# A change to a kernel

A Trainium2 kernel in Tile for eight cores. Each change is traced through the code before it is run; then its result is given, and at the end why.

## The inputs

From the reference program:

~~~python
D_MODEL = 2048
BATCH = 1
SEQ = 256
DEPTH = 1
HEAD_DIM = 128
A_GROUPS = 4
A_WIDTH = A_GROUPS * HEAD_DIM
CHUNK = 128
B_HEADS = 4
DILATED_PAIRS = ((128, 1), (512, 4), (2048, 16))
C_HEADS = 8
C_KV_HEADS = 2
C_GROUP = C_HEADS // C_KV_HEADS
CMP_LEN = 32
CMP_STRIDE = 16
SEL_LEN = 64
SEL_TOP = 16
WIN_LEN = 512
NSA_QBLOCK = 64
BAND_BLOCK = 128
MIX_WIDTH = A_WIDTH + (B_HEADS + C_HEADS) * HEAD_DIM
IN_SPLITS = (2 * A_WIDTH,
             3 * B_HEADS * HEAD_DIM,
             C_HEADS * HEAD_DIM,
             2 * C_KV_HEADS * HEAD_DIM,
             2 * C_KV_HEADS * HEAD_DIM,
             2 * C_KV_HEADS * HEAD_DIM,
             3 * C_HEADS)
IN_WIDTH = sum(IN_SPLITS)
N_MEM = 256
X_HEADS = 4
X_WIDTH = X_HEADS * HEAD_DIM
D_FF = 4 * D_MODEL
EPS = 1e-6
NEG_INF = -1e30
kernel_name = 'hybrid_gmlp_dilated_nsa_decoder'
_drawn_inputs = setup_float32
def setup_float32(seed: int = 0) -> dict:
    key = jax.random.key(0)
    ks = jax.random.split(key, 24)
    f32 = jnp.float32
    def normal(k, shape, scale):
        return jax.random.normal(k, shape, f32) * scale
    def gain(k, shape):
        return 1.0 + normal(k, shape, 0.02)
    L = DEPTH
    return {
        'x': normal(ks[0], (BATCH, SEQ, D_MODEL), 1.0),
        'mem': normal(ks[1], (BATCH, N_MEM, D_MODEL), 1.0),
        'norm_mix': gain(ks[2], (L, D_MODEL)),
        'w_in': normal(ks[3], (L, D_MODEL, IN_WIDTH), D_MODEL ** -0.5),
        'gmlp_ln_g': gain(ks[4], (L, A_WIDTH)),
        'gmlp_ln_b': normal(ks[5], (L, A_WIDTH), 0.02),
        'gmlp_w_s': normal(ks[6], (L, A_GROUPS, CHUNK, CHUNK), CHUNK ** -0.5),
        'gmlp_b_s': gain(ks[7], (L, A_GROUPS, CHUNK)),
        'cmp_pos': normal(ks[8], (L, CMP_LEN, HEAD_DIM), 0.02),
        'cmp_k_w1': normal(ks[9], (L, CMP_LEN * HEAD_DIM, HEAD_DIM), (CMP_LEN * HEAD_DIM) ** -0.5),
        'cmp_k_w2': normal(ks[10], (L, HEAD_DIM, HEAD_DIM), HEAD_DIM ** -0.5),
        'cmp_v_w1': normal(ks[11], (L, CMP_LEN * HEAD_DIM, HEAD_DIM), (CMP_LEN * HEAD_DIM) ** -0.5),
        'cmp_v_w2': normal(ks[12], (L, HEAD_DIM, HEAD_DIM), HEAD_DIM ** -0.5),
        'w_out': normal(ks[13], (L, MIX_WIDTH, D_MODEL), 0.5 * MIX_WIDTH ** -0.5),
        'norm_xattn': gain(ks[14], (L, D_MODEL)),
        'norm_mem': gain(ks[15], (L, D_MODEL)),
        'xattn_wq': normal(ks[16], (L, D_MODEL, X_WIDTH), D_MODEL ** -0.5),
        'xattn_wkv': normal(ks[17], (L, D_MODEL, 2 * X_WIDTH), D_MODEL ** -0.5),
        'xattn_wo': normal(ks[18], (L, X_WIDTH, D_MODEL), 0.5 * X_WIDTH ** -0.5),
        'norm_mlp': gain(ks[19], (L, D_MODEL)),
        'w_up': normal(ks[20], (L, D_MODEL, D_FF), D_MODEL ** -0.5),
        'w_down': normal(ks[21], (L, D_FF, D_MODEL), 0.5 * D_FF ** -0.5),
        'final_norm': gain(ks[22], (D_MODEL,)),
    }
def setup_float32(seed=0):
    import zlib
    import numpy as np
    out = dict(_drawn_inputs(seed))
    spreads = {}
    factors = {'norm_mix': 8.0,
     'gmlp_ln_g': 8.0,
     'gmlp_ln_b': 8.0,
     'gmlp_b_s': 8.0,
     'cmp_pos': 29.976,
     'norm_xattn': 8.0,
     'norm_mem': 8.0,
     'norm_mlp': 17.63,
     'final_norm': 8.076}
    for name, (base, spread) in spreads.items():
        noise = np.random.default_rng([zlib.crc32(name.encode()), seed]).standard_normal(out[name].shape)
        drawn = base * np.exp(spread * noise) if base else spread * noise
        out[name] = jnp.asarray(drawn.astype(out[name].dtype))
    for name, factor in factors.items():
        out[name] = (out[name] * factor).astype(out[name].dtype)
    return out
def setup_inputs():
    return {k: jnp.asarray(v).astype(jnp.bfloat16) for k, v in setup_float32(0).items()}
~~~

## The kernel

This version passes the check below. Parts that the changes do not touch are left out, as marked.

~~~python
import math
from concourse import mybir
import concourse.bass as bass
BF = mybir.dt.bfloat16
FH = mybir.dt.float16
F32 = mybir.dt.float32
I32 = mybir.dt.int32
AF = mybir.ActivationFunctionType
OP = mybir.AluOpType
AX = mybir.AxisListType
G8 = [list(range(8))]
EPS = 1e-6
NEG = -1e30
SC = 128 ** -0.5
def input_shard_spec():
    c = ("core_a", "core_b", "hbm")
    return {
        "mem": (None, "core_a", None),
        "xattn_wkv": (None, None, ("core_b", "hbm")),
        "w_out": (None, None, c),
        "w_up": (None, None, c),
        "w_down": (None, c, None),
# ... lines 23 to 32 left out
def kernel(tc, ins, outs):
    nc = tc.nc
    V, A, P, T, S = nc.vector, nc.scalar, nc.gpsimd, nc.tensor, nc.sync
    out = outs[0]
    def dep(inst, on):
        tc.add_manual_dep(
            inst.ins, on.ins.name,
            mybir.DependencyInfo(mybir.DependencyClass.Sync, mybir.DependencyReason.DATA),
            reason="pace",
        )
    def mm(o, l, r, start, stop, **k):
        return T.matmul(o, lhsT=l, rhs=r, start=start, stop=stop, **k)
    pid = S.partition_id()
    pidv = V.partition_id()
    E = mybir.EngineType
    def bnd(e, lo, hi):
        return nc.s_assert_within(e, lo, hi, skip_runtime_bounds_check_because="a function of the core index, in range for 0..7")
    from contextlib import ExitStack
    with ExitStack() as st:
        cst = st.enter_context(tc.sbuf_pool(name="cst", bufs=1))
        wk = st.enter_context(tc.sbuf_pool(name="wk", bufs=2))
        ps = st.enter_context(tc.psum_pool(name="ps", bufs=2))
# ... lines 55 to 57 left out
        s1p = s1.__enter__()
        def T_(shape, dt, name, pool=None, **k):
            return (pool or cst).tile(shape, dt, name=name, **k)
        def acc(shape, dt=F32, name="acc"):
            return ps.tile(shape, dt, name=name, tag="acc", bufs=4)
        def tp(shape, dt=F32, name="tp"):
            return ps.tile(shape, dt, name=name, tag="tp", bufs=2)
        x_sb = T_([128, 2, 2048], BF, "x_sb", s1p, tag="x_sb")
# ... lines 66 to 69 left out
        A.dma_start(out=rows[:], in_=ins["norm_mix"][0].rearrange("(k p) -> k p", p=128))
# ... lines 71 to 82 left out
        onb = T_([128, 128], BF, "onb")
        P.memset(onb[:], 1.0)
        idf = T_([128, 128], F32, "idf")
# ... lines 86 to 116 left out
        Nall = T_([128, 8, 256], FH, "Nall")
        Qall = T_([128, 8, 64], FH, "Qall")
        HPall = T_([128, 8, 60], F32, "HPall")
        KVm = T_([128, 8, 256], FH, "KVm")
        mixA = T_([128, 8, 256], FH, "mixA")
        mixC = T_([128, 8, 256], FH, "mixC")
        QP = T_([128, 8, 128], F32, "QP")
        SSr = T_([1, 8, 32], F32, "SSr")
        OA = T_([128, 8, 128], FH, "OA")
        X2R = T_([128, 2, 256], F32, "X2R")
        X2a = [T_([128, 8, 256], BF, f"X2a{i}") for i in range(2)]
        PR = [T_([128, 8, 256], BF, f"PR{i}") for i in range(2)]
        recv = [KTall, Nall, Qall, HPall, KVm, mixA, mixC, QP, SSr, OA, X2R, *X2a, *PR]
        cc = st.enter_context(tc.collective(replica_groups=G8, shared_outs=[t[:] for t in recv], sems=len(recv) + 2))
        nsem = [0]
        def send(dst, src, **pat):
            s = cc.sems[nsem[0]]
            nsem[0] += 1
            inc = cc.remote_dma_broadcast_einops(dst[:], src, remote_sem=s, **pat)
            cc.wait_inc(s, inc, acquire=[dst[:]])
        AG = dict(repeat="R p f -> S p R f")
# ... lines 138 to 140 left out
        bsb = T_([128, 64], BF, "bsb")
        gf8 = T_([8, 256], BF, "gf8")
        P.dma_start(out=rows2[8:12, :], in_=ins["cmp_pos"][0])
        P.dma_start(out=rows2[0:4, :], in_=ins["gmlp_ln_g"][0].rearrange("(k p) -> k p", p=128))
        P.dma_start(out=rows2[4:8, :], in_=ins["gmlp_ln_b"][0].rearrange("(k p) -> k p", p=128))
        P.dma_start(out=rows2[12:28, :], in_=ins["norm_mem"][0].rearrange("(k p) -> k p", p=128))
        P.dma_start(out=rows2[28:30, :], in_=ins["norm_xattn"][0].rearrange("(k p) -> k p", p=128))
        P.dma_start(out=rows2[30:32, :], in_=ins["norm_mlp"][0].rearrange("(k p) -> k p", p=128))
        P.dma_start(out=wsr[:], in_=ins["gmlp_w_s"][0].rearrange("g t s -> (g t) s"))
        P.dma_start(out=bsb[:], in_=ins["gmlp_b_s"][0].flatten().partition_broadcast(128))
        P.dma_start(out=gf8[:], in_=ins["final_norm"].rearrange("(f n) -> f n", f=8))
        def warm(n):
            pw = ps.tile([128, 512], F32, name="warm", tag="po", bufs=2)
            for i in range(n):
                mm(pw[:, 0:128], onb[:], onb[:], True, True)
        warm(36)
        def ln_exp(o, l, i, scale):
            A.activation(l, i, AF.Ln, bias=eps[:], scale=scale)
            A.activation(o, l, AF.Exp, scale=-0.5)
        rsl = T_([128, 8], F32, "rsl")
        ss = T_([128, 8], F32, "ss")
        junk = [T_([128, 1024], BF, f"junk{i}", s1p) for i in range(2)]
        def sq_V(src, col):
            V.scalar_tensor_tensor(junk[0][:, 0:1024], src, 1.0, src, OP.mult, OP.mult, accum_out=ss[:, col:col + 1])
        def sq_A(src, col, n=1024):
            o = junk[1][:] if n == 1024 else mT[:].rearrange("p a b -> p (a b)")
            A.activation(o, src, AF.Square, accum_out=ss[:, col:col + 1])
        def dgm(i, name):
            if i < 2:
                V.tensor_add(ss[:, 2 * i:2 * i + 1], ss[:, 2 * i:2 * i + 1], ss[:, 2 * i + 1:2 * i + 2])
            ln_exp(rsl[:, 2 * i + 1:2 * i + 2], rsl[:, 2 * i:2 * i + 1], ss[:, 2 * i:2 * i + 1], 1.0 / 2048)
            dg = T_([128, 128], FH, name, s1p)
            def rest():
                V.tensor_scalar(dg[:], idf[:], rsl[:, 2 * i + 1:2 * i + 2], None, OP.mult)
            return dg, rest
        def xT(src, dg, q):
            pt = acc([128, 4, 128], name="pt")
            for k in range(4):
                mm(pt[:, k, :], src[:, 512 * q + 128 * k:512 * q + 128 * k + 128], dg[:], True, True)
            return pt
        def ev_V(d, pt, gain, q):
            V.tensor_tensor(d, pt[:], gain[:, 4 * q:4 * q + 4].unsqueeze(2).to_broadcast([128, 4, 128]), OP.mult)
        def ev_A(d, pt, gain, q):
            for k in range(4):
                A.activation(d[:, k, :], pt[:, k, :], AF.Copy, scale=gain[:, 4 * q + k:4 * q + k + 1])
        hT = T_([128, 16, 256], FH, "hT", s1p)
        mT = T_([128, 16, 128], FH, "mT", s1p)
# ... lines 188 to 190 left out
        dg0, dr0 = dgm(0, "dg0")
        prt = tp([128, 16], BF, "prt")
        T.transpose(prt[:], rows[:, :], idb[0:16, 0:16])
        V.tensor_copy(gmix[:], prt[:])
        sq_V(x_sb[:, 1, 0:1024], 2)
        dr0()
        sq_A(x_sb[:, 1, 1024:2048], 3)
        hs0 = lambda q: hT[:, 4 * q:4 * q + 4, 0:128]
        hs1 = lambda q: hT[:, 4 * q:4 * q + 4, 128:256]
        p0 = [xT(x_sb[:, 0, :], dg0, q) for q in range(2)]
        ev_V(hs0(0), p0[0], gmix, 0)
        dg1, dr1 = dgm(1, "dg1")
        ev_A(hs0(1), p0[1], gmix, 1)
        p0 += [xT(x_sb[:, 0, :], dg0, q) for q in range(2, 4)]
        dr1()
        ev_V(hs0(2), p0[2], gmix, 2)
        ev_V(hs0(3), p0[3], gmix, 3)
        p1 = [xT(x_sb[:, 1, :], dg1, q) for q in range(4)]
        ev_A(hs1(0), p1[0], gmix, 0)
        ev_V(hs1(1), p1[1], gmix, 1)
        ev_V(hs1(2), p1[2], gmix, 2)
        ev_A(hs1(3), p1[3], gmix, 3)
        ktm = T_([128, 2, 256], FH, "ktm")
        pks = [acc([128, 256], name="pk") for b in range(2)]
        for h in range(2):
            for b in range(2):
# ... lines 217 to 227 left out
        cq = T_([128, 2], F32, "cq")
# ... lines 229 to 240 left out
        cntB = T_([128, 256], FH, "cntB")
# ... lines 242 to 247 left out
        mK = T_([128, 15], BF, "mK")
        V.tensor_copy(mK[:], cv[:, bass.ds(bnd(7 - pidv, 0, 7), 15)])
        rv = T_([128, 1], F32, "rv")
        V.tensor_scalar(rv[:], mK[:, 0:1], -0.5, None, OP.is_ge)
        tri = T_([128, 128], F32, "tri", s1p)
        V.tensor_scalar(tri[:], mrow[:, 112:240], pif[:], None, OP.is_ge)
        tri16 = T_([128, 16], F32, "tri16")
        V.tensor_copy(tri16[:], tri[:, bass.ds(pidv * 16, 16)])
        qtm = T_([128, 8, 2, 2, 16], FH, "qtm")
        for b in range(2):
            pk = acc([128, 256], name="pk")
            for k in range(16):
                mm(pk[:], wqt[:, k, 128 * b:128 * b + 128], hT[:, k, :], k == 0, k == 15)
            src = pk[:].rearrange("p (h s j) -> p s h j", h=2, s=8)
            if b == 0:
                A.activation(qtm[:, :, b, :, :], src, AF.Copy, scale=cq[:, 0:1])
            else:
                qev = V.tensor_scalar(qtm[:, :, b, :, :], src, cq[:, 0:1], None, OP.mult)
        send(Qall, qtm[:].rearrange("p s b h j -> p s (b h j)"), **A2A)
        xcol = T_([128, 2, 256], BF, "xcol")
        wo_sb = T_([128, 16, 256], BF, "wo_sb")
        w1k = T_([128, 4, 128], BF, "w1k")
        w1v = T_([128, 4, 128], BF, "w1v")
        w2k = T_([128, 128], BF, "w2k")
        w2v = T_([128, 128], BF, "w2v")
        m_sb = T_([128, 2048], BF, "m_sb", s1p, tag="x_sb")
        wkv = T_([128, 16, 256], BF, "wkv", s1p, tag="wkt")
        wq = T_([128, 2, 512], BF, "wq")
        wxo = T_([128, 4, 256], BF, "wxo")
        wup = T_([128, 16, 1024], BF, "wup")
        def load(o, i, after):
            d = S.dma_start(out=o, in_=i)
            dep(d, after)
        def load_up(i, after):
            wu = ins["w_up"][0].rearrange("(r b p) n -> p b r n", p=128, b=2)
            load(wup[:].rearrange("p (r b) n -> p b r n", b=2)[:, i // 4, 2 * (i % 4):2 * (i % 4) + 2, :], wu[:, i // 4, 2 * (i % 4):2 * (i % 4) + 2, :], after)
# ... lines 284 to 287 left out
        C0 = 2.0 * math.sqrt(2.0 / math.pi)
        def gelu_sig(xc, xx):
            V.scalar_tensor_tensor(xx, xc, C0 * 0.044715, xc, OP.mult, OP.mult)
            V.scalar_tensor_tensor(xx, xx, C0, xc, OP.add, OP.mult)
            A.activation(xx, xx, AF.Exp, scale=-1.0)
            A.activation(xx, xx, AF.Ln, bias=1.0)
            A.activation(xx, xx, AF.Exp, scale=-1.0)
        nbm = T_([128, 2, 128], FH, "nbm")
# ... lines 296 to 301 left out
        pws = tp([128, 64], BF, "pws")
        T.transpose(pws[:], wsr[:], idb[0:64, 0:64])
        nbx = T_([128, 256], F32, "nbx", s1p, tag="u1")
        nbs = T_([128, 256], F32, "nbs", s1p, tag="u2")
        pnf = pn[:].rearrange("p h n -> p (h n)")
        V.tensor_scalar(nbx[:], pnf, -7.5, None, OP.max)
        gelu_sig(nbx[:], nbs[:])
        rowsT = T_([128, 32], F32, "rowsT")
        V.tensor_copy(rowsT[:], prt2[:])
        lng, lnb, pos = rowsT[:, 0:4], rowsT[:, 4:8], rowsT[:, 8:12]
        gmem, gxat, gmlp = rowsT[:, 12:28], rowsT[:, 28:30], rowsT[:, 30:32]
        wsT = T_([128, 4, 16], BF, "wsT")
        V.tensor_tensor(wsT[:], pws[:].rearrange("p (g t) -> p g t", g=4), tri16[:].unsqueeze(1).to_broadcast([128, 4, 16]), OP.mult)
        pw1 = tp([128, 64], name="pw1")
        mm(pw1[:], onb[:], wsT[:].rearrange("p g t -> p (g t)"), True, True)
        bia = T_([128, 4, 16], F32, "bia")
        for g in range(4):
            V.scalar_tensor_tensor(bia[:, g, :], pw1[:, 16 * g:16 * g + 16], lnb[:, g:g + 1], bsb[:, 16 * g:16 * g + 16], OP.mult, OP.add)
        hO = T_([128, 16, 32], FH, "hO", s1p)
        V.tensor_copy(
            hO[:].rearrange("p k (h j) -> p (k h) j", h=2),
            hT[:].rearrange("p k (h q j) -> p (k h) q j", h=2, q=8)[:, :, bass.ds(pidv, 1), :].rearrange("p a q j -> p a (q j)"),
        )
        nev = V.scalar_tensor_tensor(nbm[:].rearrange("p h n -> p (h n)"), nbs[:], cq[:, 1:2], pnf, OP.max, OP.mult)
        send(Nall, nbm[:].rearrange("p b t -> p (b t)"), **AG)
        load(w2k[:], ins["cmp_k_w2"][0], nev)
        load(w2v[:], ins["cmp_v_w2"][0], nev)
        load(wkv[:], ins["xattn_wkv"][0].rearrange("(k p) n -> p k n", p=128), nev)
        kcg = T_([128, 2, 2, 15, 4], FH, "kcg")
        for i in range(2):
            for g in range(2):
                first = (2 + i) * 128 + g * 64
                v = KTall[:].rearrange("p r (m j) -> p (r m) j", j=4)
                sl = v[:, bass.ds(bnd(first + pidv, first, first + 7), 60), :].rearrange("p (n q) j -> p n q j", q=4)[:, :, 0, :]
                V.tensor_tensor(kcg[:, i, g, :, :], sl, pos.unsqueeze(1).to_broadcast([128, 15, 4]), OP.add)
        vT = T_([128, 2, 2, 2, 128], FH, "vT")
        pvt = tp([128, 8, 128], FH, "pvt")
        for i in range(2):
            for g in range(2):
                for h in range(2):
                    T.transpose(pvt[:, 4 * i + 2 * g + h, :], KTall[:, 5 + 2 * i, 256 * g + 128 * h:256 * g + 128 * h + 128], idh[:])
        A.copy(vT[:].rearrange("p a b c d -> p (a b c d)"), pvt[:].rearrange("p a b -> p (a b)"))
        Qs = Qall[:, 2:8, :].rearrange("p r (b t) -> p (r b) t", b=2)
        qg = [Qall[:, 4 + 2 * g:6 + 2 * g, :].rearrange("p r t -> p (r t)") for g in range(2)]
        sc = []
        for g in range(2):
            pS = acc([128, 2, 256], name="pS")
            for i in range(2):
                mm(pS[:, i, :], qg[g], KTall[:, 4 + 2 * i, 256 * g:256 * g + 256], True, False)
                mm(pS[:, i, :], idb[:], mC[:], False, True)
            sc.append(pS)
        pSd = acc([128, 256], name="pSd")
        for h in range(4):
            mm(pSd[32 * h:32 * h + 32, :], Qs[:, h, :], KTall[:, h // 2, 256 * (h % 2):256 * (h % 2) + 256], True, False, tile_position=(0, 32 * h))
            mm(pSd[32 * h:32 * h + 32, :], idb[:, 32 * h:32 * h + 32], mB[:], False, True, tile_position=(0, 32 * h))
        nm = T_([128, 8], F32, "nm")
        den = T_([128, 8], F32, "den")
        wgh = T_([128, 8], F32, "wgh")
        pb_ = [T_([128, 2, 256], FH, f"pb{g}") for g in range(3)]
        for g in range(2):
            V.tensor_reduce(nm[:, 2 * g:2 * g + 2], sc[g][:], AX.X, OP.max, negate=True)
            for i in range(2):
                A.activation(pb_[g][:, i, :], sc[g][:, i, :], AF.Exp, bias=nm[:, 2 * g + i:2 * g + i + 1], accum_out=den[:, 2 * g + i:2 * g + i + 1])
        V.tensor_reduce(nm[:, 4:5], pSd[:], AX.X, OP.max, negate=True)
        A.activation(pb_[2][:, 0, :], pSd[:], AF.Exp, bias=nm[:, 4:5])
        hp = T_([128, 60], F32, "hp")
        ph = tp([128, 60], name="ph")
        for i in range(2):
            for j in range(4):
                mm(ph[:, 30 * i:30 * i + 30], (w1k, w1v)[i][:, j, :], kcg[:, i, :, :, j].rearrange("p g n -> p (g n)"), j == 0, j == 3)
        hev = V.tensor_copy(hp[:], ph[:])
        send(HPall, hp[:], **AG)
        load(xcol[:], ins["x"][0].rearrange("(h p) n -> p h n", p=128)[:, :, bass.ds(pid * 256, 256)], hev)
        for i in range(2):
            load(wo_sb[:, 8 * i:8 * i + 8, :], ins["w_out"][0].rearrange("(k p) n -> p k n", p=128)[:, 8 * i:8 * i + 8, :], hev)
        load(wq[:], ins["xattn_wq"][0].rearrange("(k p) n -> p k n", p=128), hev)
        load(wxo[:], ins["xattn_wo"][0].rearrange("(k p) n -> p k n", p=128), hev)
        pg = tp([128, 2, 3], name="pg")
        for h in range(4):
            for k in range(16):
                mm(pg[32 * h:32 * h + 32, :, :], hO[:, k, :],
                   wgt[:, k, :].rearrange("p (g r b) -> p g r b", g=2, r=4)[:, :, h, :],
                   k == 0, k == 15, tile_position=(0, 32 * h))
        V.scalar_tensor_tensor(pb_[2][:, 1, :], pb_[2][:, 0, :], 1.0, cntB[:], OP.mult, OP.mult, accum_out=den[:, 4:5])
        V.reciprocal(wgh[:, 4:5], den[:, 4:5])
        V.tensor_scalar(pb_[2][:, 1, :], pb_[2][:, 1, :], wgh[:, 4:5], None, OP.mult)
        ptd = tp([128, 2, 128], FH, "ptd")
        for i in range(2):
            T.transpose(ptd[:, i, :], pb_[2][:, 1, 128 * i:128 * i + 128], idh[:])
        pTd = T_([128, 2, 128], FH, "pTd")
        gt = T_([128, 6], F32, "gt")
        V.tensor_scalar(gt[:], pg[:].rearrange("p g b -> p (g b)"), -40.0, None, OP.max)
        A.activation(gt[:], gt[:], AF.Exp, scale=-1.0)
        A.activation(gt[:], gt[:], AF.Ln, bias=1.0)
        A.activation(gt[:], gt[:], AF.Exp, scale=-1.0)
        A.copy(pTd[:], ptd[:])
        ux = Qall[:, 0:2, :]
        uc = T_([128, 2, 64], F32, "uc")
        ug = T_([128, 2, 64], F32, "ug")
        V.tensor_scalar(uc[:], ux, -7.5, None, OP.max)
        V.reciprocal(wgh[:, 0:4], den[:, 0:4])
        gelu_sig(uc[:], ug[:])
        V.tensor_tensor(wgh[:, 0:4].rearrange("p (g i) -> p g i", g=2), wgh[:, 0:4].rearrange("p (g i) -> p g i", g=2), gt[:].rearrange("p (g i) -> p g i", g=2)[:, :, 1:3], OP.mult)
        pOs = []
        for g in range(2):
            pt = tp([128, 4, 128], FH, "ptt")
            for i in range(2):
                V.tensor_scalar(pb_[g][:, i, :], pb_[g][:, i, :], wgh[:, 2 * g + i:2 * g + i + 1], None, OP.mult)
                for h in range(2):
                    T.transpose(pt[:, 2 * i + h, :], pb_[g][:, i, 128 * h:128 * h + 128], idh[:])
            pT = T_([128, 4, 128], FH, f"pT{g}")
            A.copy(pT[:], pt[:])
            pO = ps.tile([128, 128], F32, name="pO", tag="po", bufs=2)
            for i in range(2):
                for h in range(2):
                    mm(pO[:], vT[:, i, g, h, :], pT[:, 2 * i + h, :], i == 0 and h == 0, False)
            pOs.append(pO)
        gz = gt[:].rearrange("p (g i) -> p g i", g=2)[:, :, 0]
        V.tensor_scalar(gz, gz, rv[:], None, OP.mult)
        V.tensor_tensor(ug[:], ug[:], ux, OP.mult)
        u4 = ug[:].rearrange("p r (b c t) -> p (r b) c t", b=2, c=2)
        ua = T_([128, 4, 2, 16], F32, "ua")
        ub = T_([128, 4, 2, 16], F32, "ub")
        V.tensor_tensor(ua[:].rearrange("p g c t -> p g (c t)"), ug[:].rearrange("p r (b x) -> p (r b) x", b=2), lng.unsqueeze(2).to_broadcast([128, 4, 32]), OP.mult)
        V.tensor_tensor(ub[:], u4, bia[:].unsqueeze(2).to_broadcast([128, 4, 2, 16]), OP.mult)
        sq_A(m_sb[:], 4, 2048)
        ln_exp(rsl[:, 5:6], rsl[:, 4:5], ss[:, 4:5], 1.0 / 2048)
        dgM = T_([128, 128], FH, "dgM", s1p)
        V.tensor_scalar(dgM[:], idf[:], rsl[:, 5:6], None, OP.mult)
        mix = T_([128, 16, 32], FH, "mix")
        pOd = acc([128, 128], name="pOd")
        for h in range(4):
            for i in range(2):
                mm(pOd[:, 32 * h:32 * h + 32], Nall[:, 4 + h, 128 * i:128 * i + 128], pTd[:, i, 32 * h:32 * h + 32], i == 0, i == 1)
        A.copy(mix[:, 4:8, :].rearrange("p a b -> p (a b)"), pOd[:])
        vh = T_([128, 2, 512], FH, "vh", s1p)
        st6 = T_([128, 2, 4, 6], F32, "st6")
        mv = T_([128, 2, 2], F32, "mv")
        vl = T_([128, 4], F32, "vl")
        vin = [Nall[:, 0:4, 128 * c:128 * c + 128] for c in range(2)]
        for c in range(2):
            for g in range(4):
                V.bn_stats(st6[:, c, g, :], vin[c][:, g, :])
            V.bn_aggr(mv[:, c, :], st6[:, c, :, :])
            ln_exp(vl[:, 2 * c + 1:2 * c + 2], vl[:, 2 * c:2 * c + 1], mv[:, c, 1:2], 1.0)
        for c in range(2):
            V.tensor_scalar(vh[:, c, :].rearrange("p (g f) -> p g f", g=4), vin[c], mv[:, c, 0:1], vl[:, 2 * c + 1:2 * c + 2], OP.subtract, OP.mult)
        psv = acc([128, 4, 2, 16], name="psv")
        for c in range(2):
            for g in range(4):
                mm(psv[:, g, c, :], vh[:, c, 128 * g:128 * g + 128], wsT[:, g, :], True, True)
        hs = T_([128, 60], F32, "hs")
        V.tensor_reduce(hs[:], HPall[:].rearrange("p r f -> p f r"), AX.X, OP.add)
        h2 = T_([128, 60], F32, "h2")
        h3 = T_([128, 60], F32, "h3")
        V.tensor_scalar(h3[:], hs[:], -7.5, None, OP.max)
        gelu_sig(h3[:], h2[:])
        V.tensor_tensor(ua[:], psv[:], ua[:], OP.mult)
        V.tensor_tensor(mix[:, 0:4, :].rearrange("p a b -> p (a b)").bitcast(BF), ua[:].rearrange("p g c t -> p (g c t)"), ub[:].rearrange("p g c t -> p (g c t)"), OP.add)
        send(mixA, mix[:, 0:8, :].rearrange("p a b -> p (a b)"), **AG)
        hk = T_([128, 60], FH, "hk")
        V.tensor_tensor(hk[:], h2[:], hs[:], OP.mult)
        pkc = tp([128, 30], name="pkc")
        mm(pkc[:], w2k[:], hk[:, 0:30], True, True)
        pvc = tp([15, 2, 128], name="pvc")
        for g in range(2):
            mm(pvc[:, g, :], hk[:, 30 + 15 * g:45 + 15 * g], w2v[:], True, True)
        kc = T_([128, 30], FH, "kc")
        V.tensor_copy(kc[:], pkc[:])
        vc = T_([15, 2, 128], FH, "vc")
        A.copy(vc[:], pvc[:])
        mTq = lambda q: mT[:, 4 * q:4 * q + 4, :]
        pSc = acc([128, 2, 15], name="pSc")
        for g in range(2):
            mm(pSc[:, g, :], qg[g], kc[:, 15 * g:15 * g + 15], True, False)
            mm(pSc[:, g, :], idb[:], mK[:], False, True)
        pm = [xT(m_sb[:], dgM, q) for q in range(2)]
        V.tensor_reduce(nm[:, 6:8], pSc[:], AX.X, OP.max, negate=True)
        pc_ = T_([128, 2, 15], FH, "pc_")
        for g in range(2):
            A.activation(pc_[:, g, :], pSc[:, g, :], AF.Exp, bias=nm[:, 6 + g:7 + g], accum_out=den[:, 6 + g:7 + g])
        V.reciprocal(wgh[:, 6:8], den[:, 6:8])
        V.tensor_tensor(wgh[:, 6:8], wgh[:, 6:8], gz, OP.mult)
        V.tensor_tensor(pc_[:], pc_[:], wgh[:, 6:8].unsqueeze(2).to_broadcast([128, 2, 15]), OP.mult)
        ptc = tp([15, 2, 128], FH, "ptc")
        for g in range(2):
            T.transpose(ptc[:, g, :], pc_[:, g, :], idh[:])
        pcT = T_([15, 2, 128], FH, "pcT")
        V.tensor_copy(pcT[:], ptc[:])
        for g in range(2):
            mm(pOs[g][:], vc[:, g, :], pcT[:, g, :], False, True)
        V.tensor_copy(mix[:, 8:12, :].rearrange("p a b -> p (a b)"), pOs[0][:])
        mev = A.copy(mix[:, 12:16, :].rearrange("p a b -> p (a b)"), pOs[1][:])
        send(mixC, mix[:, 8:16, :].rearrange("p a b -> p (a b)"), **AG)
        for i in range(3):
            load_up(i, mev)
        ev_V(mTq(0), pm[0], gmem, 0)
        ev_A(mTq(1), pm[1], gmem, 1)
        pm += [xT(m_sb[:], dgM, q) for q in range(2, 4)]
        ev_V(mTq(2), pm[2], gmem, 2)
        ev_A(mTq(3), pm[3], gmem, 3)
        x1m = T_([128, 2, 256], F32, "x1m")
        x1g = T_([128, 2, 256], BF, "x1g")
        sq = T_([128, 2, 256], BF, "sq")
        pxs = []
        def proj(b, fs):
            for f in fs:
                src = (mixA if f < 8 else mixC)[:, :, 32 * (f % 8):32 * (f % 8) + 32]
                if f < 4:
                    src = src.bitcast(BF)
                mm(pxs[b][:].rearrange("p r h j -> p r (h j)"), wo_sb[:, f, 128 * b:128 * b + 128], src, False, f == 15, skip_group_check=True)
        for b in range(2):
# ... lines 514 to 516 left out
            proj(b, range(8))
        def kvproj(b):
            pk = acc([128, 128], name="pkv")
            for k in range(16):
                mm(pk[:], wkv[:, k, 128 * b:128 * b + 128], mT[:, k, :], k == 0, k == 15)
            return pk
# ... lines 523 to 552 left out
        pvt = tp([128, 8, 128], FH, "pvt2")
# ... lines 554 to 576 left out
        px_ = T_([128, 256], FH, "px_")
        A.activation(px_[:], pSx[:].rearrange("p a b -> p (a b)"), AF.Exp, bias=rx[:, 3:4], scale=rx[:, 2:3], accum_out=rx[:, 4:5])
        V.reciprocal(rx[:, 5:6], rx[:, 4:5])
        V.tensor_scalar(px_[:], px_[:], rx[:, 5:6], None, OP.mult)
        ptx = tp([128, 2, 128], FH, "ptx")
        for a in range(2):
            T.transpose(ptx[:, a, :], px_[:, 128 * a:128 * a + 128], idh[:])
        pTx = T_([128, 2, 128], FH, "pTx")
        V.tensor_copy(pTx[:], ptx[:])
        pOx = ps.tile([128, 128], F32, name="pOx", tag="po", bufs=2)
        for h in range(4):
            for a in range(2):
                mm(pOx[:, 32 * h:32 * h + 32], vmT[:, a, h, :], pTx[:, a, 32 * h:32 * h + 32], a == 0, a == 1)
        ox = T_([128, 128], FH, "ox")
        oev = V.tensor_copy(ox[:], pOx[:])
        send(OA, ox[:], **AG)
        for i in range(6, 8):
            load_up(i, oev)
# ... lines 595 to 612 left out
        wdn = late.tile([128, 8, 2048], BF, name="wdn")
        for i in range(8):
            load(wdn[:, i:i + 1, :], ins["w_down"][0].rearrange("(k p) n -> p k n", p=128)[:, i:i + 1, :], x2ev)
        hid = late.tile([128, 8, 2, 128], BF, name="hid")
        pus = {}
        def up(f, b):
            if b == 0:
                pus[f] = acc([128, 8, 2, 16], name="pu")
            for r in range(8):
                mm(pus[f][:].rearrange("p r h j -> p (r h j)"), wup[:, 2 * r + b, 128 * f:128 * f + 128], X2a[b][:, r, :], b == 0 and r == 0, b == 1 and r == 7)
        def act(f):
            rl = wk.tile([128, 8, 2, 16], F32, name="rl", tag="rl")
            A.activation(rl[:], pus[f][:], AF.Relu)
            V.tensor_tensor(hid[:, f, :, :].rearrange("p h (r j) -> p r h j", r=8), rl[:], rl[:], OP.mult)
        for f in range(4):
            up(f, 0)
        x2t = late.tile([128, 2, 256], F32, name="x2t")
# ... lines 630 to 650 left out
        gf = late.tile([128, 256], F32, name="gf")
# ... lines 652 to 656 left out
        pb = tp([128, 2], name="pb")
# ... lines 658 to 660 left out
        part = late.tile([128, 2, 2048], BF, name="part")
        YA = [t[:].bitcast(BF) for t in (mixA, mixC)]
        def down(h, c):
            pd = acc([128, 512], name="pd")
            for k in range(8):
                mm(pd[:], hid[:, k, h, :], wdn[:, k, 512 * c:512 * c + 512], k == 0, k == 7)
            (A.copy if c % 2 == 0 else V.tensor_copy)(part[:, h, 512 * c:512 * c + 512], pd[:])
        def finish(h):
            pf = tp([128, 256], name="pf")
            for r in range(8):
                mm(pf[:], idb[:], PR[h][:, r, :], r == 0, r == 7)
            x3 = T_([128, 256], F32, f"x3{h}")
            V.scalar_tensor_tensor(x3[:], pf[:], r2[:, 4 + h:5 + h], X2R[:, h, :], OP.mult, OP.add)
            s3 = T_([128, 3], F32, f"s3{h}")
            A.activation(jk[:], x3[:], AF.Square, accum_out=s3[:, 0:1])
            pb = tp([128, 1], name="pb3")
            mm(pb[:], bo[:], s3[:, 0:1], True, True)
            ln_exp(s3[:, 2:3], s3[:, 1:2], pb[:], 1.0 / 2048)
            xg = T_([128, 256], F32, f"xg{h}")
            V.tensor_tensor(xg[:], x3[:], gf[:], OP.mult)
            y = T_([128, 256], BF, f"y{h}")
            V.tensor_scalar(y[:], xg[:], s3[:, 2:3], None, OP.mult)
            send(YA[h], y[:], **AG)
            S.dma_start(out=out[0, 128 * h:128 * h + 128, :].rearrange("(r p) (f n) -> (p f) r n", r=8, f=8), in_=YA[h])
        def ship(h):
            send(PR[h], part[:, h, :], rearrange="R (S p) (f n) -> S (p f) R n", sizes=dict(p=16, f=8))
        for c in range(4):
            down(0, c)
        ship(0)
        for c in range(3):
            down(1, c)
        finish(0)
        down(1, 3)
        ship(1)
        finish(1)
~~~

## The check

Each version is built for the chip and then run in the instruction-level simulator with its race detector on. The run must end, and the outputs must be finite and agree with the reference within bounds. A version can fail by a data race, a semaphore race, a deadlock, NaN or inf, wrong values, a read of memory that it has not written, or a refusal by the build. The simulator fills memory that was never written with NaN and refuses most reads of bytes that still belong to an earlier tile. Tile gives a tile its slot at its first write; tiles of one tag take their slots in the order in which the code first writes them, while other ready work may be reordered; a deadlock over slots is found when the kernel is built. The race detector takes semaphore waits and drains, with what follows from them, as order. Queue order serves between TensorE's matmuls and transposes, except in the row-tile case below; on another engine it does not order a compute instruction's write after an earlier compute instruction's read, whatever the distance. It also counts as data races, when nothing orders them, two engines on one PSUM bank and 32-partition quadrant, reads included; two matmuls from different row tiles of one tiling mode into one bank and quadrant; and two Pool instructions in which different Q7 cores both read or both write the same 16 partitions, the cores being counted from each operand's start partition. A wait on an engine's compute instruction covers its earlier compute instructions. Most reads of SBUF or PSUM bytes last written under another tensor's name are refused, padding included.

## Change 1, to the kernel above

~~~diff
--- before.py
+++ after.py
@@ -149,11 +149,15 @@
         P.dma_start(out=wsr[:], in_=ins["gmlp_w_s"][0].rearrange("g t s -> (g t) s"))
         P.dma_start(out=bsb[:], in_=ins["gmlp_b_s"][0].flatten().partition_broadcast(128))
         P.dma_start(out=gf8[:], in_=ins["final_norm"].rearrange("(f n) -> f n", f=8))
-        def warm(n):
-            pw = ps.tile([128, 512], F32, name="warm", tag="po", bufs=2)
+        zb = T_([128, 128], BF, "zb")
+        V.memset(zb[:], 0.0)
+        wz = T_([128, 512], BF, "wz")
+        V.memset(wz[:], 0.5)
+        def warm(n, w=512):
+            pw = ps.tile([128, 512], F32, name="warm", tag="wm", bufs=1)
             for i in range(n):
-                mm(pw[:, 0:128], onb[:], onb[:], True, True)
-        warm(36)
+                mm(pw[:, 0:w], onb[:], wz[:, 0:w], True, True)
+        warm(14)
         def ln_exp(o, l, i, scale):
             A.activation(l, i, AF.Ln, bias=eps[:], scale=scale)
             A.activation(o, l, AF.Exp, scale=-0.5)
@@ -163,10 +167,9 @@
         def sq_V(src, col):
             V.scalar_tensor_tensor(junk[0][:, 0:1024], src, 1.0, src, OP.mult, OP.mult, accum_out=ss[:, col:col + 1])
         def sq_A(src, col, n=1024):
-            o = junk[1][:] if n == 1024 else mT[:].rearrange("p a b -> p (a b)")
-            A.activation(o, src, AF.Square, accum_out=ss[:, col:col + 1])
+            A.activation(junk[1][:, 0:n], src, AF.Square, accum_out=ss[:, col:col + 1])
         def dgm(i, name):
-            if i < 2:
+            if True:
                 V.tensor_add(ss[:, 2 * i:2 * i + 1], ss[:, 2 * i:2 * i + 1], ss[:, 2 * i + 1:2 * i + 2])
             ln_exp(rsl[:, 2 * i + 1:2 * i + 2], rsl[:, 2 * i:2 * i + 1], ss[:, 2 * i:2 * i + 1], 1.0 / 2048)
             dg = T_([128, 128], FH, name, s1p)
@@ -197,15 +200,16 @@
         sq_A(x_sb[:, 1, 1024:2048], 3)
         hs0 = lambda q: hT[:, 4 * q:4 * q + 4, 0:128]
         hs1 = lambda q: hT[:, 4 * q:4 * q + 4, 128:256]
-        p0 = [xT(x_sb[:, 0, :], dg0, q) for q in range(2)]
+        dg1, dr1 = dgm(1, "dg1")
+        p0 = [xT(x_sb[:, 0, :], dg0, q) for q in range(4)]
+        warm(2)
         ev_V(hs0(0), p0[0], gmix, 0)
-        dg1, dr1 = dgm(1, "dg1")
         ev_A(hs0(1), p0[1], gmix, 1)
-        p0 += [xT(x_sb[:, 0, :], dg0, q) for q in range(2, 4)]
         dr1()
         ev_V(hs0(2), p0[2], gmix, 2)
         ev_V(hs0(3), p0[3], gmix, 3)
         p1 = [xT(x_sb[:, 1, :], dg1, q) for q in range(4)]
+        warm(1)
         ev_A(hs1(0), p1[0], gmix, 0)
         ev_V(hs1(1), p1[1], gmix, 1)
         ev_V(hs1(2), p1[2], gmix, 2)
@@ -253,6 +257,11 @@
         V.tensor_scalar(tri[:], mrow[:, 112:240], pif[:], None, OP.is_ge)
         tri16 = T_([128, 16], F32, "tri16")
         V.tensor_copy(tri16[:], tri[:, bass.ds(pidv * 16, 16)])
+        hO = T_([128, 16, 32], FH, "hO", s1p)
+        V.tensor_copy(
+            hO[:].rearrange("p k (h j) -> p (k h) j", h=2),
+            hT[:].rearrange("p k (h q j) -> p (k h) q j", h=2, q=8)[:, :, bass.ds(pidv, 1), :].rearrange("p a q j -> p a (q j)"),
+        )
         qtm = T_([128, 8, 2, 2, 16], FH, "qtm")
         for b in range(2):
             pk = acc([128, 256], name="pk")
@@ -310,23 +319,6 @@
         V.tensor_copy(rowsT[:], prt2[:])
         lng, lnb, pos = rowsT[:, 0:4], rowsT[:, 4:8], rowsT[:, 8:12]
         gmem, gxat, gmlp = rowsT[:, 12:28], rowsT[:, 28:30], rowsT[:, 30:32]
-        wsT = T_([128, 4, 16], BF, "wsT")
-        V.tensor_tensor(wsT[:], pws[:].rearrange("p (g t) -> p g t", g=4), tri16[:].unsqueeze(1).to_broadcast([128, 4, 16]), OP.mult)
-        pw1 = tp([128, 64], name="pw1")
-        mm(pw1[:], onb[:], wsT[:].rearrange("p g t -> p (g t)"), True, True)
-        bia = T_([128, 4, 16], F32, "bia")
-        for g in range(4):
-            V.scalar_tensor_tensor(bia[:, g, :], pw1[:, 16 * g:16 * g + 16], lnb[:, g:g + 1], bsb[:, 16 * g:16 * g + 16], OP.mult, OP.add)
-        hO = T_([128, 16, 32], FH, "hO", s1p)
-        V.tensor_copy(
-            hO[:].rearrange("p k (h j) -> p (k h) j", h=2),
-            hT[:].rearrange("p k (h q j) -> p (k h) q j", h=2, q=8)[:, :, bass.ds(pidv, 1), :].rearrange("p a q j -> p a (q j)"),
-        )
-        nev = V.scalar_tensor_tensor(nbm[:].rearrange("p h n -> p (h n)"), nbs[:], cq[:, 1:2], pnf, OP.max, OP.mult)
-        send(Nall, nbm[:].rearrange("p b t -> p (b t)"), **AG)
-        load(w2k[:], ins["cmp_k_w2"][0], nev)
-        load(w2v[:], ins["cmp_v_w2"][0], nev)
-        load(wkv[:], ins["xattn_wkv"][0].rearrange("(k p) n -> p k n", p=128), nev)
         kcg = T_([128, 2, 2, 15, 4], FH, "kcg")
         for i in range(2):
             for g in range(2):
@@ -334,13 +326,14 @@
                 v = KTall[:].rearrange("p r (m j) -> p (r m) j", j=4)
                 sl = v[:, bass.ds(bnd(first + pidv, first, first + 7), 60), :].rearrange("p (n q) j -> p n q j", q=4)[:, :, 0, :]
                 V.tensor_tensor(kcg[:, i, g, :, :], sl, pos.unsqueeze(1).to_broadcast([128, 15, 4]), OP.add)
+        wsT = T_([128, 4, 16], BF, "wsT")
+        V.tensor_tensor(wsT[:], pws[:].rearrange("p (g t) -> p g t", g=4), tri16[:].unsqueeze(1).to_broadcast([128, 4, 16]), OP.mult)
         vT = T_([128, 2, 2, 2, 128], FH, "vT")
         pvt = tp([128, 8, 128], FH, "pvt")
         for i in range(2):
             for g in range(2):
                 for h in range(2):
                     T.transpose(pvt[:, 4 * i + 2 * g + h, :], KTall[:, 5 + 2 * i, 256 * g + 128 * h:256 * g + 128 * h + 128], idh[:])
-        A.copy(vT[:].rearrange("p a b c d -> p (a b c d)"), pvt[:].rearrange("p a b -> p (a b)"))
         Qs = Qall[:, 2:8, :].rearrange("p r (b t) -> p (r b) t", b=2)
         qg = [Qall[:, 4 + 2 * g:6 + 2 * g, :].rearrange("p r t -> p (r t)") for g in range(2)]
         sc = []
@@ -354,35 +347,45 @@
         for h in range(4):
             mm(pSd[32 * h:32 * h + 32, :], Qs[:, h, :], KTall[:, h // 2, 256 * (h % 2):256 * (h % 2) + 256], True, False, tile_position=(0, 32 * h))
             mm(pSd[32 * h:32 * h + 32, :], idb[:, 32 * h:32 * h + 32], mB[:], False, True, tile_position=(0, 32 * h))
-        nm = T_([128, 8], F32, "nm")
-        den = T_([128, 8], F32, "den")
-        wgh = T_([128, 8], F32, "wgh")
-        pb_ = [T_([128, 2, 256], FH, f"pb{g}") for g in range(3)]
-        for g in range(2):
-            V.tensor_reduce(nm[:, 2 * g:2 * g + 2], sc[g][:], AX.X, OP.max, negate=True)
-            for i in range(2):
-                A.activation(pb_[g][:, i, :], sc[g][:, i, :], AF.Exp, bias=nm[:, 2 * g + i:2 * g + i + 1], accum_out=den[:, 2 * g + i:2 * g + i + 1])
-        V.tensor_reduce(nm[:, 4:5], pSd[:], AX.X, OP.max, negate=True)
-        A.activation(pb_[2][:, 0, :], pSd[:], AF.Exp, bias=nm[:, 4:5])
         hp = T_([128, 60], F32, "hp")
         ph = tp([128, 60], name="ph")
         for i in range(2):
             for j in range(4):
                 mm(ph[:, 30 * i:30 * i + 30], (w1k, w1v)[i][:, j, :], kcg[:, i, :, :, j].rearrange("p g n -> p (g n)"), j == 0, j == 3)
-        hev = V.tensor_copy(hp[:], ph[:])
-        send(HPall, hp[:], **AG)
-        load(xcol[:], ins["x"][0].rearrange("(h p) n -> p h n", p=128)[:, :, bass.ds(pid * 256, 256)], hev)
-        for i in range(2):
-            load(wo_sb[:, 8 * i:8 * i + 8, :], ins["w_out"][0].rearrange("(k p) n -> p k n", p=128)[:, 8 * i:8 * i + 8, :], hev)
-        load(wq[:], ins["xattn_wq"][0].rearrange("(k p) n -> p k n", p=128), hev)
-        load(wxo[:], ins["xattn_wo"][0].rearrange("(k p) n -> p k n", p=128), hev)
         pg = tp([128, 2, 3], name="pg")
         for h in range(4):
             for k in range(16):
                 mm(pg[32 * h:32 * h + 32, :, :], hO[:, k, :],
                    wgt[:, k, :].rearrange("p (g r b) -> p g r b", g=2, r=4)[:, :, h, :],
                    k == 0, k == 15, tile_position=(0, 32 * h))
-        V.scalar_tensor_tensor(pb_[2][:, 1, :], pb_[2][:, 0, :], 1.0, cntB[:], OP.mult, OP.mult, accum_out=den[:, 4:5])
+        pw1 = tp([128, 64], name="pw1")
+        mm(pw1[:], onb[:], wsT[:].rearrange("p g t -> p (g t)"), True, True)
+        nm = T_([128, 8], F32, "nm")
+        den = T_([128, 8], F32, "den")
+        wgh = T_([128, 8], F32, "wgh")
+        pb_ = [T_([128, 2, 256], FH, f"pb{g}") for g in range(3)]
+        V.tensor_reduce(nm[:, 4:5], pSd[:], AX.X, OP.max, negate=True)
+        nev = V.scalar_tensor_tensor(nbm[:].rearrange("p h n -> p (h n)"), nbs[:], cq[:, 1:2], pnf, OP.max, OP.mult)
+        send(Nall, nbm[:].rearrange("p b t -> p (b t)"), **AG)
+        A.activation(pb_[2][:, 0, :], pSd[:], AF.Exp, bias=nm[:, 4:5])
+        hev = V.tensor_copy(hp[:], ph[:])
+        send(HPall, hp[:], **AG)
+        load(w2k[:], ins["cmp_k_w2"][0], nev)
+        load(w2v[:], ins["cmp_v_w2"][0], nev)
+        load(wkv[:], ins["xattn_wkv"][0].rearrange("(k p) n -> p k n", p=128), nev)
+        load(xcol[:], ins["x"][0].rearrange("(h p) n -> p h n", p=128)[:, :, bass.ds(pid * 256, 256)], hev)
+        for i in range(2):
+            load(wo_sb[:, 8 * i:8 * i + 8, :], ins["w_out"][0].rearrange("(k p) n -> p k n", p=128)[:, 8 * i:8 * i + 8, :], hev)
+        load(wq[:], ins["xattn_wq"][0].rearrange("(k p) n -> p k n", p=128), hev)
+        load(wxo[:], ins["xattn_wo"][0].rearrange("(k p) n -> p k n", p=128), hev)
+        for g in range(2):
+            V.tensor_reduce(nm[:, 2 * g:2 * g + 2], sc[g][:], AX.X, OP.max, negate=True)
+            for i in range(2):
+                A.activation(pb_[g][:, i, :], sc[g][:, i, :], AF.Exp, bias=nm[:, 2 * g + i:2 * g + i + 1], accum_out=den[:, 2 * g + i:2 * g + i + 1])
+            if g == 0:
+                V.scalar_tensor_tensor(pb_[2][:, 1, :], pb_[2][:, 0, :], 1.0, cntB[:], OP.mult, OP.mult, accum_out=den[:, 4:5])
+        A.copy(vT[:].rearrange("p a b c d -> p (a b c d)"), pvt[:].rearrange("p a b -> p (a b)"))
+        sq_V(m_sb[:, 0:1024], 4)
         V.reciprocal(wgh[:, 4:5], den[:, 4:5])
         V.tensor_scalar(pb_[2][:, 1, :], pb_[2][:, 1, :], wgh[:, 4:5], None, OP.mult)
         ptd = tp([128, 2, 128], FH, "ptd")
@@ -402,7 +405,9 @@
         V.reciprocal(wgh[:, 0:4], den[:, 0:4])
         gelu_sig(uc[:], ug[:])
         V.tensor_tensor(wgh[:, 0:4].rearrange("p (g i) -> p g i", g=2), wgh[:, 0:4].rearrange("p (g i) -> p g i", g=2), gt[:].rearrange("p (g i) -> p g i", g=2)[:, :, 1:3], OP.mult)
-        pOs = []
+        pO2 = ps.tile([128, 256], F32, name="pO2", tag="po", bufs=1)
+        mm(pO2[:], zb[:], wz[:, 0:256], True, False, skip_group_check=True)
+        pOs = [pO2[:, 0:128], pO2[:, 128:256]]
         for g in range(2):
             pt = tp([128, 4, 128], FH, "ptt")
             for i in range(2):
@@ -411,23 +416,23 @@
                     T.transpose(pt[:, 2 * i + h, :], pb_[g][:, i, 128 * h:128 * h + 128], idh[:])
             pT = T_([128, 4, 128], FH, f"pT{g}")
             A.copy(pT[:], pt[:])
-            pO = ps.tile([128, 128], F32, name="pO", tag="po", bufs=2)
+            pO = pOs[g]
             for i in range(2):
                 for h in range(2):
-                    mm(pO[:], vT[:, i, g, h, :], pT[:, 2 * i + h, :], i == 0 and h == 0, False)
-            pOs.append(pO)
+                    mm(pO, vT[:, i, g, h, :], pT[:, 2 * i + h, :], False, False, skip_group_check=True)
+            if g == 0:
+                sq_A(m_sb[:, 1024:2048], 5)
         gz = gt[:].rearrange("p (g i) -> p g i", g=2)[:, :, 0]
         V.tensor_scalar(gz, gz, rv[:], None, OP.mult)
         V.tensor_tensor(ug[:], ug[:], ux, OP.mult)
+        bia = T_([128, 4, 16], F32, "bia")
+        for g in range(4):
+            V.scalar_tensor_tensor(bia[:, g, :], pw1[:, 16 * g:16 * g + 16], lnb[:, g:g + 1], bsb[:, 16 * g:16 * g + 16], OP.mult, OP.add)
         u4 = ug[:].rearrange("p r (b c t) -> p (r b) c t", b=2, c=2)
         ua = T_([128, 4, 2, 16], F32, "ua")
         ub = T_([128, 4, 2, 16], F32, "ub")
         V.tensor_tensor(ua[:].rearrange("p g c t -> p g (c t)"), ug[:].rearrange("p r (b x) -> p (r b) x", b=2), lng.unsqueeze(2).to_broadcast([128, 4, 32]), OP.mult)
         V.tensor_tensor(ub[:], u4, bia[:].unsqueeze(2).to_broadcast([128, 4, 2, 16]), OP.mult)
-        sq_A(m_sb[:], 4, 2048)
-        ln_exp(rsl[:, 5:6], rsl[:, 4:5], ss[:, 4:5], 1.0 / 2048)
-        dgM = T_([128, 128], FH, "dgM", s1p)
-        V.tensor_scalar(dgM[:], idf[:], rsl[:, 5:6], None, OP.mult)
         mix = T_([128, 16, 32], FH, "mix")
         pOd = acc([128, 128], name="pOd")
         for h in range(4):
@@ -439,28 +444,34 @@
         mv = T_([128, 2, 2], F32, "mv")
         vl = T_([128, 4], F32, "vl")
         vin = [Nall[:, 0:4, 128 * c:128 * c + 128] for c in range(2)]
-        for c in range(2):
-            for g in range(4):
-                V.bn_stats(st6[:, c, g, :], vin[c][:, g, :])
-            V.bn_aggr(mv[:, c, :], st6[:, c, :, :])
-            ln_exp(vl[:, 2 * c + 1:2 * c + 2], vl[:, 2 * c:2 * c + 1], mv[:, c, 1:2], 1.0)
-        for c in range(2):
-            V.tensor_scalar(vh[:, c, :].rearrange("p (g f) -> p g f", g=4), vin[c], mv[:, c, 0:1], vl[:, 2 * c + 1:2 * c + 2], OP.subtract, OP.mult)
-        psv = acc([128, 4, 2, 16], name="psv")
-        for c in range(2):
-            for g in range(4):
-                mm(psv[:, g, c, :], vh[:, c, 128 * g:128 * g + 128], wsT[:, g, :], True, True)
         hs = T_([128, 60], F32, "hs")
-        V.tensor_reduce(hs[:], HPall[:].rearrange("p r f -> p f r"), AX.X, OP.add)
         h2 = T_([128, 60], F32, "h2")
         h3 = T_([128, 60], F32, "h3")
+        def bn(c, gs):
+            for g in gs:
+                V.bn_stats(st6[:, c, g, :], vin[c][:, g, :])
+            if gs[-1] == 3:
+                V.bn_aggr(mv[:, c, :], st6[:, c, :, :])
+        def vnorm(c):
+            V.tensor_scalar(vh[:, c, :].rearrange("p (g f) -> p g f", g=4), vin[c], mv[:, c, 0:1], vl[:, 2 * c + 1:2 * c + 2], OP.subtract, OP.mult)
+        V.tensor_reduce(hs[:], HPall[:].rearrange("p r f -> p f r"), AX.X, OP.add)
+        bn(0, [0])
         V.tensor_scalar(h3[:], hs[:], -7.5, None, OP.max)
-        gelu_sig(h3[:], h2[:])
-        V.tensor_tensor(ua[:], psv[:], ua[:], OP.mult)
-        V.tensor_tensor(mix[:, 0:4, :].rearrange("p a b -> p (a b)").bitcast(BF), ua[:].rearrange("p g c t -> p (g c t)"), ub[:].rearrange("p g c t -> p (g c t)"), OP.add)
-        send(mixA, mix[:, 0:8, :].rearrange("p a b -> p (a b)"), **AG)
+        bn(0, [1])
+        V.scalar_tensor_tensor(h2[:], h3[:], C0 * 0.044715, h3[:], OP.mult, OP.mult)
+        bn(0, [2])
+        V.scalar_tensor_tensor(h2[:], h2[:], C0, h3[:], OP.add, OP.mult)
+        A.activation(h2[:], h2[:], AF.Exp, scale=-1.0)
+        A.activation(h2[:], h2[:], AF.Ln, bias=1.0)
+        A.activation(h2[:], h2[:], AF.Exp, scale=-1.0)
+        bn(0, [3])
+        ln_exp(vl[:, 1:2], vl[:, 0:1], mv[:, 0, 1:2], 1.0)
+        bn(1, [0, 1, 2, 3])
+        ln_exp(vl[:, 3:4], vl[:, 2:3], mv[:, 1, 1:2], 1.0)
         hk = T_([128, 60], FH, "hk")
         V.tensor_tensor(hk[:], h2[:], hs[:], OP.mult)
+        vnorm(0)
+        vnorm(1)
         pkc = tp([128, 30], name="pkc")
         mm(pkc[:], w2k[:], hk[:, 0:30], True, True)
         pvc = tp([15, 2, 128], name="pvc")
@@ -470,31 +481,41 @@
         V.tensor_copy(kc[:], pkc[:])
         vc = T_([15, 2, 128], FH, "vc")
         A.copy(vc[:], pvc[:])
+        psv = acc([128, 4, 2, 16], name="psv")
+        for c in range(2):
+            for g in range(4):
+                mm(psv[:, g, c, :], vh[:, c, 128 * g:128 * g + 128], wsT[:, g, :], True, True)
         mTq = lambda q: mT[:, 4 * q:4 * q + 4, :]
         pSc = acc([128, 2, 15], name="pSc")
         for g in range(2):
             mm(pSc[:, g, :], qg[g], kc[:, 15 * g:15 * g + 15], True, False)
             mm(pSc[:, g, :], idb[:], mK[:], False, True)
-        pm = [xT(m_sb[:], dgM, q) for q in range(2)]
+        V.tensor_tensor(ua[:], psv[:], ua[:], OP.mult)
         V.tensor_reduce(nm[:, 6:8], pSc[:], AX.X, OP.max, negate=True)
         pc_ = T_([128, 2, 15], FH, "pc_")
         for g in range(2):
             A.activation(pc_[:, g, :], pSc[:, g, :], AF.Exp, bias=nm[:, 6 + g:7 + g], accum_out=den[:, 6 + g:7 + g])
+        V.tensor_tensor(mix[:, 0:4, :].rearrange("p a b -> p (a b)").bitcast(BF), ua[:].rearrange("p g c t -> p (g c t)"), ub[:].rearrange("p g c t -> p (g c t)"), OP.add)
+        send(mixA, mix[:, 0:8, :].rearrange("p a b -> p (a b)"), **AG)
         V.reciprocal(wgh[:, 6:8], den[:, 6:8])
         V.tensor_tensor(wgh[:, 6:8], wgh[:, 6:8], gz, OP.mult)
         V.tensor_tensor(pc_[:], pc_[:], wgh[:, 6:8].unsqueeze(2).to_broadcast([128, 2, 15]), OP.mult)
+        warm(2)
         ptc = tp([15, 2, 128], FH, "ptc")
         for g in range(2):
             T.transpose(ptc[:, g, :], pc_[:, g, :], idh[:])
         pcT = T_([15, 2, 128], FH, "pcT")
         V.tensor_copy(pcT[:], ptc[:])
         for g in range(2):
-            mm(pOs[g][:], vc[:, g, :], pcT[:, g, :], False, True)
-        V.tensor_copy(mix[:, 8:12, :].rearrange("p a b -> p (a b)"), pOs[0][:])
-        mev = A.copy(mix[:, 12:16, :].rearrange("p a b -> p (a b)"), pOs[1][:])
+            mm(pOs[g], vc[:, g, :], pcT[:, g, :], False, True, skip_group_check=True)
+        V.tensor_copy(mix[:, 8:12, :].rearrange("p a b -> p (a b)"), pOs[0])
+        mev = A.copy(mix[:, 12:16, :].rearrange("p a b -> p (a b)"), pOs[1])
         send(mixC, mix[:, 8:16, :].rearrange("p a b -> p (a b)"), **AG)
         for i in range(3):
             load_up(i, mev)
+        dgM, drM = dgm(2, "dgM")
+        drM()
+        pm = [xT(m_sb[:], dgM, q) for q in range(2)]
         ev_V(mTq(0), pm[0], gmem, 0)
         ev_A(mTq(1), pm[1], gmem, 1)
         pm += [xT(m_sb[:], dgM, q) for q in range(2, 4)]
@@ -583,7 +604,7 @@
             T.transpose(ptx[:, a, :], px_[:, 128 * a:128 * a + 128], idh[:])
         pTx = T_([128, 2, 128], FH, "pTx")
         V.tensor_copy(pTx[:], ptx[:])
-        pOx = ps.tile([128, 128], F32, name="pOx", tag="po", bufs=2)
+        pOx = ps.tile([128, 128], F32, name="pOx", tag="po", bufs=1)
         for h in range(4):
             for a in range(2):
                 mm(pOx[:, 32 * h:32 * h + 32], vmT[:, a, h, :], pTx[:, a, 32 * h:32 * h + 32], a == 0, a == 1)
@@ -687,9 +708,8 @@
         for c in range(4):
             down(0, c)
         ship(0)
-        for c in range(3):
+        for c in range(4):
             down(1, c)
+        ship(1)
         finish(0)
-        down(1, 3)
-        ship(1)
         finish(1)
~~~

### Trace

1. Diff, in order.
 - warm: new SBUF `zb` [128,128] and `wz` [128,512] (BF); PSUM tag "po" is replaced by "wm", bufs=1.
 - sq_A writes `junk[1][:, 0:n]`; dgm always adds columns 2i and 2i+1.
 - p0: four xT before the evacuations; dgm(1) earlier; `warm(2)` and `warm(1)`.
 - hO copied before qtm.
 - wsT moves after kcg, pw1 after pg, bia after gz; nev and the Nall send move after pSd's reduce; the sc reduces and exps and the vT copy come after hev.
 - m_sb's squares are split: V into ss column 4, A into column 5.
 - pO2, one [128,256] tile of tag "po" bufs=1, replaces two pO tiles; it is opened by a zero matmul.
 - bn, gelu, vnorm and psv are interleaved; the mixA send comes later; dgM is built after the mixC send.
 - pOx takes po bufs=1.
 - Tail: ship(1) comes before finish(0).

2. PSUM space. Printed tags: acc 4, tp 2, po 1, wm 1, which is 8 banks, the number per partition. Before it was 4+2+2. `pw` is [128,512] F32, 2048 bytes, one bank; a 512-column matmul is at the limit and legal. Omitted lines may name further tiles and are not judged.

3. warm operands. `onb` comes from `P.memset(onb[:], 1.0)`, `wz` from `V.memset(wz[:], 0.5)` over all 512 columns; slices 0:512 are covered. The tile is never read, so its release follows its own matmuls, and each later warm call reuses the slot on TensorE alone.

4. Do four p0 tiles block the acc tag? They take all four slots. p0[0] is freed by `ev_V(hs0(0), p0[0], gmix, 0)`, which needs gmix (from prt, tag tp) and no later acc tile. dr1 needs dgm(1), whose ss columns 2 and 3 come from sq_V and sq_A above it. p1's four tiles follow as p0's are freed. No cycle.

5. hO moved up. It reads all of hT at `bass.ds(pidv, 1)` on the q axis of 8. hT columns 0:128 come from hs0, 128:256 from hs1, all written above. Same values; the move only orders it sooner.

6. tp slots, the main deadlock suspicion. The printed order is pws, pvt, ph, pg, pw1, ptd, ptt, ptt, pkc, pvc, ptc; prt2's tile is in omitted lines.
 - pws is freed by wsT on V, after kcg, which needs the received KTall and pos.
 - pvt is now freed late, by A.copy to vT, which follows pb_[2]'s exp and the sc exps. Those need the V reduces of sc, placed after hev. hev needs ph.
 - Can ph be starved? It can take pws's slot once wsT has run, and wsT needs neither pvt's release nor ph. hev then frees ph, and pg takes a slot.
 - pw1 needs a second one: A.copy of pvt needs pSd, sc and V's reduces, none needing pw1 or pg. It runs.

7. Next: pw1 stays live until bia, which is now after the two ptt. With pw1 in one slot and pg in the other, ptd needs pg freed by `V.tensor_scalar(gt[:], pg...)`. V reaches that after pb_[2]'s scaling, with no need of ptd. Then ptd, ptt and ptt can rotate through one slot, each freed by an A.copy. If a ptt were instead to take pw1's slot, bia needs only pw1, lnb and bsb; ahead of it on V stand pb_ scalings, gz and ug, none reading ptt. No cycle either way.

8. acc after pSd: pOd, psv, pSc, pm. sc tiles go by their exps, pSd by its exp, pOd by A.copy, psv by the ua product, pSc by the pc_ exps. psv now comes after pkc and pvc, which use tp. No acc tile waits on a later one.

9. pO2 arithmetic. `mm(pO2[:], zb[:], wz[:, 0:256], True, False, ...)` writes 0 x 0.5 = 0 to 256 columns and sets their written-bits. Do the two interleaved groups clear each other? Every later matmul has start False, so no second clear occurs; the Trainium skill's PSUM page says such a matmul adds where the bit is set. Group 0: four matmuls in columns 0:128; group 1: four in 128:256; then one vc matmul each with K=15. The sums equal the old ones.

10. pO2 evacuation. V.tensor_copy reads columns 0:128 and A.copy reads 128:256 of the same bank and all quadrants. The skill's PSUM page counts even two reads as a collision. Before, these were two banks, so this is a new exposure. Both are slices of one tensor, pO2, and Tile's bank tracker serializes any same-bank pair of two engines within a tensor. The same tracking puts V's copy after pOs[1]'s last matmul. Closed there. pOx reuses the slot after both copies.

11. m_sb norm. `sq_V(m_sb[:, 0:1024], 4)` and `sq_A(m_sb[:, 1024:2048], 5)` feed dgm(2): ss[4] += ss[5], then rsl 4:5 and 5:6, as formerly. ss has 8 columns. junk[1] is 1024 wide and n is 1024. mT is no longer scratch; ev_V and ev_A write it before kvproj reads it. m_sb's load is in omitted lines.

12. Softmax block. nm[4:5] precedes the pb_[2] exp; the cntB product follows that exp at g == 0 and gives den[4:5] before its reciprocal. den[0:4] is filled by four exps before `V.reciprocal(wgh[:, 0:4], ...)`. All written before read.

13. The inlined gelu: h2 = C0*0.044715*h3*h3, then (h2 + C0)*h3, exp, Ln with bias 1, exp. It equals gelu_sig(h3, h2). bn(0,[3]) and bn(1,[0..3]) end with 3, so bn_aggr runs once per c. vl pairs 1/0 and 3/2 match vnorm's `2c+1`.

14. mixA send: mix[0:4] is written by V from ua and ub, mix[4:8] by A.copy of pOd; both precede the send. bia is written before ub reads it.

15. Semaphores. `nsem` follows send order, among the printed sends: Qall, Nall, HPall, mixA, mixC, OA, then PR0, PR1, YA0, YA1 at the tail. Every core runs the same text, so indices agree; the count stays within len(recv)+2 = 17, since no send is added. Each send has its own semaphore.

16. Tail. ship(1) reads part[:, 1], complete after four down(1, c). finish(0) sends into mixA only after PR[0] has arrived from every core; a core's part depends on its hidden layer, downstream of its mixA reads. That chain is not altered. part halves are disjoint.

17. SBUF growth: zb 256 plus wz 1024 bytes per partition; the total cannot be formed.

18. Forecast. No fault followed from the printed lines. The riskiest new access is the V and A pair reading pO2's one bank; it is closed by both being slices of the one tile `pO2`, whose engine pairs Tile orders. The late pvt and pw1 releases come next, closed by ph being able to take pws's slot once wsT has run and by bia needing no ptt. A pass is expected.

Verdict before the run: it passes the check (chance of passing: 82 in 100).

### Result

The version passed the check.

## Why change 1 passed

A near version deadlocked:

~~~text
concourse.bass_interp.DeadlockException: Deadlock detected!
Tile warm_788 (needed by I-789, InstMatmult from kernel.py::44) is waiting for a slot of tag 'po' of pool 'ps' (bufs=2); all of that tag's slots are held by pO_680, pO_695.
If the tiles on a line above must be live at the same time, raise bufs= for their tag or give some of them another tag.
Core 0, ins I-790, InstMatmult from kernel.py::44 deadlocked waiting for instruction I-789, InstMatmult from kernel.py::44 to start in instruction I-790
Core 0, ins I-792, InstMatmult from kernel.py::503 deadlocked waiting for instruction I-790, InstMatmult from kernel.py::44 to start in instruction I-792
[cut]
~~~

From that version to this one:

~~~diff
--- before.py
+++ after.py
@@ -150,8 +150,10 @@
         P.dma_start(out=bsb[:], in_=ins["gmlp_b_s"][0].flatten().partition_broadcast(128))
         P.dma_start(out=gf8[:], in_=ins["final_norm"].rearrange("(f n) -> f n", f=8))
+        zb = T_([128, 128], BF, "zb")
+        V.memset(zb[:], 0.0)
         wz = T_([128, 512], BF, "wz")
         V.memset(wz[:], 0.5)
         def warm(n, w=512):
-            pw = ps.tile([128, 512], F32, name="warm", tag="po", bufs=2)
+            pw = ps.tile([128, 512], F32, name="warm", tag="wm", bufs=1)
             for i in range(n):
                 mm(pw[:, 0:w], onb[:], wz[:, 0:w], True, True)
@@ -404,5 +406,7 @@
         gelu_sig(uc[:], ug[:])
         V.tensor_tensor(wgh[:, 0:4].rearrange("p (g i) -> p g i", g=2), wgh[:, 0:4].rearrange("p (g i) -> p g i", g=2), gt[:].rearrange("p (g i) -> p g i", g=2)[:, :, 1:3], OP.mult)
-        pOs = []
+        pO2 = ps.tile([128, 256], F32, name="pO2", tag="po", bufs=1)
+        mm(pO2[:], zb[:], wz[:, 0:256], True, False, skip_group_check=True)
+        pOs = [pO2[:, 0:128], pO2[:, 128:256]]
         for g in range(2):
             pt = tp([128, 4, 128], FH, "ptt")
@@ -413,9 +417,8 @@
             pT = T_([128, 4, 128], FH, f"pT{g}")
             A.copy(pT[:], pt[:])
-            pO = ps.tile([128, 128], F32, name="pO", tag="po", bufs=2)
+            pO = pOs[g]
             for i in range(2):
                 for h in range(2):
-                    mm(pO[:], vT[:, i, g, h, :], pT[:, 2 * i + h, :], i == 0 and h == 0, False)
-            pOs.append(pO)
+                    mm(pO, vT[:, i, g, h, :], pT[:, 2 * i + h, :], False, False, skip_group_check=True)
             if g == 0:
                 sq_A(m_sb[:, 1024:2048], 5)
@@ -505,7 +508,7 @@
         V.tensor_copy(pcT[:], ptc[:])
         for g in range(2):
-            mm(pOs[g][:], vc[:, g, :], pcT[:, g, :], False, True)
-        V.tensor_copy(mix[:, 8:12, :].rearrange("p a b -> p (a b)"), pOs[0][:])
-        mev = A.copy(mix[:, 12:16, :].rearrange("p a b -> p (a b)"), pOs[1][:])
+            mm(pOs[g], vc[:, g, :], pcT[:, g, :], False, True, skip_group_check=True)
+        V.tensor_copy(mix[:, 8:12, :].rearrange("p a b -> p (a b)"), pOs[0])
+        mev = A.copy(mix[:, 12:16, :].rearrange("p a b -> p (a b)"), pOs[1])
         send(mixC, mix[:, 8:16, :].rearrange("p a b -> p (a b)"), **AG)
         for i in range(3):
@@ -602,5 +605,5 @@
         pTx = T_([128, 2, 128], FH, "pTx")
         V.tensor_copy(pTx[:], ptx[:])
-        pOx = ps.tile([128, 128], F32, name="pOx", tag="po", bufs=2)
+        pOx = ps.tile([128, 128], F32, name="pOx", tag="po", bufs=1)
         for h in range(4):
             for a in range(2):
~~~

The place most likely to break was the slot supply of PSUM tag "po". In the near version `warm` still took a "po" slot (`tag="po", bufs=2`) while each group had its own `pO` in the same tag.

Both `pO` tiles stay live until `mix[:, 8:12, :]` and `mix[:, 12:16, :]` are copied, after the `pcT` matmuls. The `warm(2)` placed before `ptc` is issued on TensorE ahead of those closing matmuls. The message says so: `warm_788` waits for a slot of 'po', all held by `pO_680` and `pO_695`, and a matmul from another line waits behind the warm ones. Counted back from the hunk header `-505,7`, line 503 is `T.transpose(ptc[:, g, :], pc_[:, g, :], idh[:])`; its result, copied to `pcT`, feeds the closing matmuls, so the `pO` tiles can never be freed.

In this version `warm` has `tag="wm", bufs=1`, which only its own matmuls hold, so it never waits for `pO2`. The printed tags still make 4+2+1+1 = 8 banks, because both groups now share one bank as `pO2`.

Sharing is right because `mm(pO2[:], zb[:], wz[:, 0:256], True, False, ...)` clears the bank's written-bits once and writes zeros. Every later matmul into `pO2` has start False and so adds where the written-bit is set, by the Trainium skill's PSUM page; the opening matmul set the bits of all 256 columns. The V and A copies of the two halves stay ordered because both are slices of one tile.

The trace in hindsight. The forecast was right. Steps 2, 3 and 9 decided it: eight printed banks, a warm tile in a tag of its own, and one start for the shared bank. Step 3 did not name the deadlock that the separate tag prevents, `warm(2)` between the two halves of the `pOs` accumulation; step 18 put the V and A pair first instead. Steps 2, 6 and 11 touch left-out lines (further PSUM tiles, prt2, the m_sb load) and say so for each. The result settles the open doubts over tp slots, bank sharing and the SBUF total for the build and the simulator; a chip run is not run.

To carry over. When a scratch PSUM tile is added between the opening and closing matmuls of an accumulation, check whether its tag's slots are all held by the open accumulators; and when two accumulators that are open at once are merged into one bank and quadrant, check that only one start clears it.
